# A change to a kernel

A Trainium2 kernel in Tile. Each change is traced through the code before it is run; then its result is given, and at the end why.

## The inputs

From the reference program:

~~~python
D_MODEL = 1024
BATCH = 1
SEQ = 512
DEPTH = 1
GRID_W = 64
HEAD_DIM = 64
NA_HEADS = 8
NA_KH_MAX = 8
NA_KW = 16
NA_QBLK = 16
NA_BAND = 2 * NA_KW
NA_W = NA_HEADS * HEAD_DIM
GQA_HEADS = 8
GQA_KV_HEADS = 2
GQA_QBLK = 128
ROPE_THETA = 10000.0
GQA_Q_W = GQA_HEADS * HEAD_DIM
GQA_KV_W = GQA_KV_HEADS * HEAD_DIM
MEM_TOKENS = 256
MEM_HEADS = 4
MEM_HEAD_DIM = 128
MEM_W = MEM_HEADS * MEM_HEAD_DIM
N_BRANCH = 3
BRANCH_WIDTH = 512
GATE_W = N_BRANCH * D_MODEL
IN_W = 3 * NA_W + GQA_Q_W + 2 * GQA_KV_W + MEM_W + GATE_W
N_EXPERTS = 16
EC_CAPACITY_FACTOR = 2
D_FF_EXPERT = 1024
LN_EPS = 1e-5
RMS_EPS = 1e-6
DN_ALPHA = (2 * DEPTH) ** 0.25
DN_BETA = (8 * DEPTH) ** -0.25
NEG_INF = -1e30
kernel_name = "hybrid_natten_gqa_mem_ec_moe_deepnorm"
_drawn_inputs = setup_inputs
def setup_inputs(seed: int = 0) -> dict:
    key = jax.random.key(seed)
    ks = jax.random.split(key, 20)
    def nrm(k, shape, scale):
        return jax.random.normal(k, shape, jnp.float32) * scale
    return {
        "x": nrm(ks[0], (BATCH, SEQ, D_MODEL), 1.0),
        "mem": nrm(ks[1], (BATCH, MEM_TOKENS, D_MODEL), 1.0),
        "w_in": nrm(ks[2], (DEPTH, D_MODEL, IN_W), D_MODEL ** -0.5),
        "b_gate": nrm(ks[3], (DEPTH, GATE_W), 0.1),
        "na_rpb": nrm(ks[4], (DEPTH, NA_HEADS, 2 * NA_KH_MAX - 1, 2 * NA_KW - 1), 0.05),
        "gqa_q_gain": 1.0 + nrm(ks[5], (DEPTH, HEAD_DIM), 0.1),
        "gqa_k_gain": 1.0 + nrm(ks[6], (DEPTH, HEAD_DIM), 0.1),
        "w_mem_kv": nrm(ks[7], (DEPTH, D_MODEL, 2 * MEM_W), D_MODEL ** -0.5),
        "w_branch": nrm(ks[8], (DEPTH, N_BRANCH, BRANCH_WIDTH, D_MODEL), BRANCH_WIDTH ** -0.5),
        "w_out": nrm(ks[9], (DEPTH, D_MODEL, D_MODEL), D_MODEL ** -0.5 * DN_BETA),
        "ln1_g": 1.0 + nrm(ks[10], (DEPTH, D_MODEL), 0.1),
        "ln1_b": nrm(ks[11], (DEPTH, D_MODEL), 0.02),
        "w_router": nrm(ks[12], (DEPTH, D_MODEL, N_EXPERTS), D_MODEL ** -0.5),
        "w_gate_up": nrm(ks[13], (DEPTH, N_EXPERTS, D_MODEL, 2 * D_FF_EXPERT), D_MODEL ** -0.5),
        "w_down": nrm(ks[14], (DEPTH, N_EXPERTS, D_FF_EXPERT, D_MODEL), D_FF_EXPERT ** -0.5 * DN_BETA),
        "ln2_g": 1.0 + nrm(ks[15], (DEPTH, D_MODEL), 0.1),
        "ln2_b": nrm(ks[16], (DEPTH, D_MODEL), 0.02),
    }
def setup_inputs(seed=0):
    import zlib
    import numpy as np
    out = dict(_drawn_inputs(seed))
    spreads = {}
    factors = {'b_gate': 8.0,
     'na_rpb': 26.693,
     'gqa_q_gain': 8.0,
     'gqa_k_gain': 8.0,
     'ln1_b': 2.799,
     'ln2_b': 2.869}
    for name, (base, spread) in spreads.items():
        noise = np.random.default_rng([zlib.crc32(name.encode()), seed]).standard_normal(out[name].shape)
        drawn = base * np.exp(spread * noise) if base else spread * noise
        out[name] = __import__('jax').numpy.asarray(drawn.astype(out[name].dtype))
    for name, factor in factors.items():
        out[name] = (out[name] * factor).astype(out[name].dtype)
    return out
~~~

## The kernel

This version passes the check below. Parts that the changes do not touch are left out, as marked.

~~~python
import math
from contextlib import ExitStack
import concourse.bass as bass
import concourse.tile as tile
from concourse import mybir
from concourse.masks import make_identity
from concourse._compat import with_exitstack
F32 = mybir.dt.float32
F32R = mybir.dt.float32r
F16 = mybir.dt.float16
I32 = mybir.dt.int32
AF = mybir.ActivationFunctionType
# ... lines 13 to 15 left out
P = 128
D = 1024
S = 512
KD = 8
NT = 4
# ... lines 21 to 37 left out
def _blocks():
# ... lines 39 to 46 left out
    blocks, i, r = [], 0, 0
# ... lines 48 to 64 left out
def layer_kernel(ctx: ExitStack, tc: tile.TileContext, xt, xn, first0, wu, bgate, rpb, gains, wrt,
# ... lines 66 to 68 left out
    def dump(name, ap):
        if name in dbg:
            nc.sync.dma_start(dbg[name], ap)
    cp = ctx.enter_context(tc.tile_pool(name="cp", bufs=1))
    rp = ctx.enter_context(tc.tile_pool(name="rp", bufs=1))
    sp = ctx.enter_context(tc.tile_pool(name="sp", bufs=4))
    ps = ctx.enter_context(tc.tile_pool(name="ps", bufs=1, space=PSUM))
    ctx.enter_context(tc.manual_schedule())
    def R(tag, shape, name, dt=F32, bufs=None):
        return rp.tile(shape, dt, name=name, tag=tag, bufs=bufs)
    PS_BUFS = {"mm": 3, "S": 2, "T": 2, "Y": 1}
    def PB(tag, name, shape=(P, 512)):
        return ps.tile(list(shape), F32, name=name, tag=tag, bufs=PS_BUFS[tag])
    def small(shape, name, dt=F32, bufs=2):
        return sp.tile(shape, dt, name=name, tag=name, bufs=bufs)
    def hi_lo(hi, lo, src, ref=None):
        nc.scalar.copy(hi, src)
        hi = hi if ref is None else ref
        nc.vector.tensor_tensor(lo, src, hi.bitcast(F32), op=ALU.subtract)
# ... lines 88 to 94 left out
    def rsqrt_col(var, scale):
        v, hv, y, a = (small([P, 1], n) for n in ("rq_v", "rq_h", "rq_y", "rq_a"))
        nc.gpsimd.tensor_scalar(v, var, scale, LN_EPS, op0=ALU.mult, op1=ALU.add)
# ... lines 98 to 104 left out
    att = []
    def twin(tag):
        if tag not in twins:
            if tag == "raw":
                t = R("raw", [P, 2, 1024], "raw_twin")
            else:
                if not att:
                    att.append(R("Q7", [P, 4, 1024], "att_twin"))
                t = att[0][:, 0:2] if tag == "P" else att[0][:, 2:4]
            twins[tag] = [t, 0]
        t = twins[tag]
        t[1] += 1
        return t[0][:, (t[1] - 1) % 2]
    def both_pt(pattern, **kw):
# ... lines 119 to 134 stand in the diff
        def __init__(self):
            self.nd = 0
            self.ns = 0
            self.used = 0
            self.raw = {}
            self.hl = {}
        def _dma(self):
            i = self.nd
            if 2 <= i < 10:
                if i in (2, 6):
                    self.wide = R("Q4" if i == 2 else "Q5", [P, 4, 1024], f"raw{i}")
                t = self.wide[:, (i - 2) % 4]
            else:
                t = twin("raw")
# ... lines 149 to 151 left out
            for f in after.pop(i, ()):
                f()
        def _split(self):
# ... lines 155 to 157 left out
            raw = self.raw.pop(i)
# ... lines 159 to 163 left out
            hi_lo(hi, lo, raw)
            self.hl[i] = (hi, lo)
            self.ns += 1
        def prefetch(self, n=2):
            while self.ns < min(N_UNITS, self.used + n):
                self._split()
            while self.nd < min(N_UNITS, self.ns + self.AHEAD_DMA):
                self._dma()
        def take(self, n=1):
            while self.ns < self.used + n:
                self._split()
            r = [self.hl.pop(self.used + j) for j in range(n)]
            self.used += n
            return r
    after = {}
    ws = Stream()
    fr = R("Q2", [P, 4096], "first")
    fh = R("M", [P, 4096], "firsth", F32R)
    fl = R("Q6", [P, 4096], "firstl", F32R)
# ... lines 183 to 189 left out
    class Mem:
        def __init__(self, t):
            self.t = t
# ... lines 193 to 196 left out
    xh = R("G0", [P, KD, S], "xh", F32R)
    xl = R("G1", [P, KD, S], "xl", F32R)
# ... lines 199 to 203 left out
    ws.nd = 2
# ... lines 205 to 209 left out
    ws.hl[0] = ws.hl[1] = None
    ws.ns = 2
    def split_x(c):
        hi_lo(xh[:, 2 * c:2 * c + 2], xl[:, 2 * c:2 * c + 2], xr[:, 2 * c:2 * c + 2])
    ident = cp.tile([P, P], F32, name="ident")
# ... lines 215 to 255 left out
    def t_unit(acc, u, rh, rl, low_last=False):
# ... lines 257 to 266 left out
    def n_chunk(acc, us, ah, al, m, hooks={}):
        c = slice(m * P, (m + 1) * P)
        for k in range(KD):
            hooks.get(k, lambda: None)()
            h = us[k // 4][0].rearrange("p (k c) -> p k c", k=4)[:, k % 4]
            lo = us[k // 4][1].rearrange("p (k c) -> p k c", k=4)[:, k % 4]
# ... lines 273 to 275 left out
    def wide_part(acc, u, kp, ah, al, m):
        c = slice(m * P, (m + 1) * P)
        h, lo = (x.rearrange("p (k c) -> p k c", k=2) for x in u)
        for k in range(2):
            kk = 2 * kp + k
            nc.tensor.matmul(acc, ah[:, kk, c], h[:, k], start=(kk == 0), stop=False)
            nc.tensor.matmul(acc, ah[:, kk, c], lo[:, k], start=False, stop=False)
            nc.tensor.matmul(acc, al[:, kk, c], h[:, k], start=False, stop=(kk == KD - 1))
    def first_rows(accs):
        for k in range(2):
            for m in range(2):
                nc.tensor.matmul(accs[m], mem_at(fr, k)[:, m * P:m * P + P], first_w(fr, k), start=(k == 0), stop=False)
        for k in range(2, 4):
            for a, b in ((fh, fh), (fl, fh), (fh, fl)):
                for m in range(2):
                    nc.tensor.matmul(accs[m], mem_at(a, k)[:, m * P:m * P + P], first_w(b, k), start=False, stop=False)
    def late_rows(accs, u, kp):
        h, lo = (x.rearrange("p (k c) -> p k c", k=2) for x in u)
        for a, b in ((memh, h), (meml, h), (memh, lo)):
            for k in range(2):
                for m in range(2):
                    nc.tensor.matmul(accs[m], a[:, 2 * kp + k, m * P:m * P + P], b[:, k], start=False,
                                     stop=(kp == 3 and k == 1 and b is lo))
    ST = {}
    def g_mem():
        zz = R("Q3", [P, 4, 1024], "mkvzs")
        ST["A5"] = zz[:, 0:2]
# ... lines 303 to 310 stand in the diff
            acc = PB("mm", f"mk{h}")
            t_unit(acc[:, :256], u, memh, meml)
            split_x(h)
            yield
            nc.vector.tensor_copy(mk[:, h], acc[:, :256])
        def q_item(h):
            u, = ws.take()
            ws.prefetch()
            acc = PB("mm", f"qm{h}")
            t_unit(acc, u, xh, xl)
            yield
            nc.scalar.activation(qm[:, h], acc, AF.Copy, scale=1.0 / math.sqrt(128.0))
        def v_items():
            accs = [PB("mm", f"mv{m}") for m in range(2)]
            ws.take(2)
            for a, b in ((1536, 2304), (2304, 3072), (3072, 4096)):
                first_split(a, b)
            first_rows(accs)
            yield
            for kp in range(2, 4):
                ws.prefetch(1)
                if kp == 3:
                    hi_lo(*(t[:, :1536].rearrange("p (k c) -> p k c", k=2)[:, :, :256] for t in (fh, fl, fr)))
                    ws.prefetch(2)
                u, = ws.take()
                late_rows(accs, u, kp)
                yield
            for m in range(2):
                nc.scalar.copy(mv[:, m], accs[m])
        yield from v_items()
        for h in range(4):
            yield from k_item(h)
        for h in range(4):
            yield from q_item(h)
    bg = []
    def then(*fs):
        return lambda: [f() for f in fs]
    def rope_stages(q, zs, nh, which):
        nt, m0 = (NT, 0) if which else (2, 2 * q - 2)
        n = nt * nh
        z = zs.rearrange("p m (h f) -> p (m h) f", f=64)
# ... lines 352 to 358 stand in the diff
            nc.scalar.activation(sq, z, AF.Square)
        def s2():
            nc.vector.tensor_reduce(ss, sq, axis=AX.X, op=ALU.add)
            nc.vector.tensor_scalar(ss, ss, 1.0 / 64.0, RMS_EPS, op0=ALU.mult, op1=ALU.add)
            rsqrt(rs, ss, small([P, n], f"sh{n}", bufs=1), small([P, n], f"sa{n}", bufs=1))
        def s3():
            nc.vector.tensor_tensor(z, z, rs[:, :, None].to_broadcast([P, n, 64]), op=ALU.mult)
            nc.vector.tensor_tensor(z, z, gain_t[:, which, None, :].to_broadcast([P, n, 64]), op=ALU.mult)
        def s4():
            z2 = zs.rearrange("p m (h i two) -> p m h i two", i=32, two=2)
            u2 = sqf[:, :n * 64].rearrange("p (m h i two) -> p m h i two", m=nt, i=32, two=2)
            t2 = t.rearrange("p (m h i two) -> p m h i two", m=nt, i=32, two=2)
            d2 = zr.rearrange("p (m h i two) -> p m h i two", m=nt, i=32, two=2)
# ... lines 372 to 376 left out
            for i, op in enumerate((ALU.subtract, ALU.add)):
                nc.gpsimd.tensor_tensor(d2[:, :, :, :, i], t2[:, :, :, :, i], u2[:, :, :, :, i], op=op)
        def heads_T(pairs, each=True):
            tp = PB("mm", f"rT{q}{pairs[0]}", (P, len(pairs), nt, P))
            zc = zr.rearrange("p (m c) -> p m c", m=nt)
            for i, pair in enumerate(pairs):
                for m in range(nt):
                    nc.tensor.transpose(tp[:, i, m], zc[:, m, pair * P:(pair + 1) * P], ident)
            return [tp[:, i].rearrange("p m c -> p (m c)") for i in range(len(pairs))] if each else tp
        tk = []
        def sk(g):
            if g == 0:
                tk.extend(heads_T((0,)))
            src = tk[0][g * 64:g * 64 + 64]
            for o in (0, 64):
                nc.scalar.copy(khh[o:o + 64, g], src)
            for o in (0, 64):
                nc.vector.tensor_tensor(klo[o:o + 64, g], src, khh[o:o + 64, g].bitcast(F32), op=ALU.subtract)
        def sq_(g):
# ... lines 396 to 398 left out
            d = [ST["qs"][g].rearrange("p (i h) t -> p h i t", h=2)[:, h, :, m0 * P:(m0 + 2) * P] for h in range(2)]
            for h in range(2):
                nc.scalar.copy(d[h][hb:hb + 64], src[h])
            for h in range(2):
                nc.vector.tensor_tensor(d[h][lb:lb + 64], src[h], d[h][hb:hb + 64].bitcast(F32), op=ALU.subtract)
        khh, klo = ST["khh"], ST["klo"]
        if which:
            return [s1, s2, s3, s4, lambda: sk(0), lambda: sk(1)]
        return [s1, s2, s3, s4, lambda: sq_(0), lambda: sq_(1)]
    def g_gqa():
        kk = R("Q6", [P, 4, S], "kk", F32R)
# ... lines 410 to 421 stand in the diff
            ws.prefetch(2 if m == NT - 1 else 1)
# ... lines 423 to 433 stand in the diff
                    us += ws.take()
                    ws.prefetch(2 if kp < 2 else 3 - kp)
                for i in range(2):
                    wide_part(accs[i], us[kp], kp, xh, xl, 2 * q - 2 + i)
                if q == 2 and kp % 2:
                    ws.prefetch(1 + kp // 2)
                yield
            for i in range(2):
                nc.scalar.copy(zs[:, i], accs[i])
            rope.append(rope_stages(q, zs, 8, 0))
            if q == 1:
# ... lines 445 to 465 stand in the diff
        nc.sync.dma_start(vs[64:128], v[0:64, 1:4])
    def gate_piece(g, j, dst):
        u, = ws.take()
        ws.prefetch()
        acc = PB("mm", f"gate{g}{j}")
        t_unit(acc, u, xh, xl)
        return lambda: nc.scalar.activation(dst, acc, AF.Tanh, bias=bg_t[:, g * 8 + j:g * 8 + j + 1], scale=0.5)
    def proj_piece(u, jj, yh, yl, nm):
        acc = PB("mm", nm)
        h = u[0].rearrange("p (k c) -> p k c", k=4)[:, :, jj * P:(jj + 1) * P]
        lo = u[1].rearrange("p (k c) -> p k c", k=4)[:, :, jj * P:(jj + 1) * P]
        t_piece(acc, lambda k: h[:, k], lambda k: lo[:, k], yh, yl, 4)
        return acc
    def g_branch(g, first, pre=None):
        if first:
            ST["macc"] = R("M", [P, KD, S], "macc")
        macc = ST["macc"]
        for jp in range(4):
            th = []
            for jj in range(2):
                t = R("t", [P, S], f"th{g}{jp}{jj}", bufs=2)
                th.append(t)
                ev = gate_piece(g, 2 * jp + jj, t)
                yield
                ev()
            u, = ws.take()
            ws.prefetch()
            for jj in range(2):
                j = 2 * jp + jj
                acc = proj_piece(u, jj, *ST[f"y{g}"], f"pr{g}{j}")
                yield
                if first:
                    nc.vector.scalar_tensor_tensor(macc[:, j], th[jj], 1.0, acc, op0=ALU.add, op1=ALU.mult)
                else:
                    tmp = R("tmp", [P, S], f"tm{g}{j}", bufs=2)
                    nc.vector.scalar_tensor_tensor(tmp, th[jj], 1.0, acc, op0=ALU.add, op1=ALU.mult)
                    nc.gpsimd.tensor_tensor(macc[:, j], macc[:, j], tmp, op=ALU.add)
            if pre:
                yield from pre(jp)
    def g_na_qk(hp):
        if hp == 0:
            nq = R("Q1", [P, 6, S], "nqk", F32R)
            ST["nqk"], ST["nklo"] = nq[:, 0:4], nq[:, 4:6]
        st, klo = ST["nqk"], ST["nklo"]
        for i in range(2):
            u, = ws.take()
            ws.prefetch()
# ... lines 513 to 515 left out
            for h in range(2):
# ... lines 517 to 524 left out
                else:
# ... lines 526 to 528 left out
                    for o in (hb, lb):
                        nc.vector.tensor_tensor(klo[o:o + 64, h], src, k[o:o + 64].bitcast(F32), op=ALU.subtract)
    def g_na_gates():
        sg = R("Q4", [P, KD, S], "sg")
        ST["sg"] = sg
        for j in range(8):
            ev = gate_piece(0, j, sg[:, j])
            yield
            ev()
    def recip_norm(pt, sm, heads):
        rc = small([P, 2], "rc")
        nc.vector.reciprocal(rc, sm)
        for h in range(2):
            nc.vector.tensor_scalar(heads(h), heads(h), rc[:, h:h + 1], None, op0=ALU.mult)
    class MemUnit:
        def __init__(self, hp, m):
            self.hp, self.m = hp, m
        def S(self):
            self.s = PB("S", f"ms{self.hp}{self.m}", (P, 2, 256))
            for h in range(2):
                nc.tensor.matmul(self.s[:, h], ST["qmT"][:, 2 * self.hp + h, self.m * P:(self.m + 1) * P],
                                 ST["mkT"][:, 2 * self.hp + h], start=True, stop=True)
        def soft(self):
            self.p = twin("P")[:, :512].rearrange("p (h c) -> p h c", h=2)
            nm = small([P, 2], "nm")
            self.sm = small([P, 2], "sm")
            nc.vector.tensor_reduce(nm, self.s, axis=AX.X, op=ALU.max, negate=True)
            for h in range(2):
                nc.scalar.activation(self.p[:, h], self.s[:, h], AF.Exp, bias=nm[:, h:h + 1],
                                     accum_out=self.sm[:, h:h + 1])
        def norm(self):
            recip_norm(self.p, self.sm, lambda h: self.p[:, h])
        def T(self):
            self.t = PB("T", f"mt{self.hp}{self.m}", (P, 4, P))
            for i in range(4):
                nc.tensor.transpose(self.t[:, i], self.p[:, i // 2, (i % 2) * P:(i % 2 + 1) * P], ident)
        def tev(self):
            self.pt = twin("PT")[:, :512].rearrange("p (k c) -> p k c", k=4)
            nc.vector.tensor_copy(self.pt, self.t)
        def PV(self):
            self.y = PB("Y", f"my{self.hp}{self.m}", (P, 2, P))
            for h in range(2):
                hh = 2 * self.hp + h
                for kc in range(2):
                    nc.tensor.matmul(self.y[:, h], ST["mv"][:, kc, hh * P:(hh + 1) * P], self.pt[:, 2 * h + kc],
                                     start=(kc == 0), stop=(kc == 1))
        def yev(self):
# ... lines 576 to 581 stand in the diff
        def S(self):
            self.s = []
            for h in range(2):
                g = self.hp // 2
                tok = slice(self.m * P, (self.m + 1) * P)
                q = ST["qs"][g][:, 2 * (self.hp % 2) + h, tok]
                s = PB("S", f"gs{self.hp}{self.m}{h}")
                nc.tensor.matmul(s, q, ST["khh"][:, g], start=True, stop=False)
                nc.tensor.matmul(s, q, ST["klo"][:, g], start=False, stop=True)
                self.s.append(s)
        def soft(self):
            self.p = twin("P").rearrange("p (h c) -> p h c", h=2)
            self.sm = small([P, 2], "sm")
            nm = small([P, 2], "nm")
            for h in range(2):
                nc.vector.tensor_reduce(nm[:, h:h + 1], self.s[h], axis=AX.X, op=ALU.max, negate=True)
# ... lines 598 to 627 stand in the diff
            for c in range(8):
                p0 = bq * 64 + c
                nc.sync.dma_start(bf[p0:p0 + 57:8], bass.AP(
                    tensor=rpb.tensor, offset=rpb.offset + 2 * hp * 8 * 63 + 15 - 8 * bq - c,
                    ap=[[64 * 63, 8], [63, 16], [1, 48]]))
        if hp % 2 == 0:
            bm = R("Q4", [P, 2, 3, 256], f"bm{hp}")
        else:
            bm = ST["b01"][:, 2:4].rearrange("p a n -> p (a n)")[:, :1536].rearrange("p (h t n) -> p h t n", h=2, t=3)
        for ty in range(3):
            for h in range(2):
# ... lines 639 to 643 left out
        ST[f"bm{hp}"] = bm
    class NaUnit:
        BLK = (0, 1, 3, 4)
        def __init__(self, hp, cp2):
            self.hp, self.cp2 = hp, cp2
            self.id = f"{hp}{cp2}"
        def S(self):
            self.s = [PB("S", f"ns{self.id}{h}", (P, 2, 256)) for h in range(2)]
            for i in range(2):
                cb = 2 * self.cp2 + i
                k0 = self.BLK[cb] * 64
                q = [ST["nqk"][:, h, cb * P:(cb + 1) * P] for h in range(2)]
                for h in range(2):
                    nc.tensor.matmul(self.s[h][:, i], q[h], ST["nqk"][:, 2 + h, k0:k0 + 256], start=True, stop=False)
                for h in range(2):
                    nc.tensor.matmul(self.s[h][:, i], q[h], ST["nklo"][:, h, k0:k0 + 256], start=False, stop=True)
        def soft(self):
            self.p = twin("P").rearrange("p (h i c) -> p h i c", h=2, i=2)
            nm = small([P, 2, 2], "nm4")
            self.sm = small([P, 2, 2], "sm4")
            bm = ST[f"bm{self.hp}"]
            for h in range(2):
                nc.vector.tensor_tensor(self.p[:, h], self.s[h], bm[:, h, self.cp2:self.cp2 + 2], op=ALU.add)
                nc.vector.tensor_reduce(nm[:, h], self.p[:, h], axis=AX.X, op=ALU.max, negate=True)
                for i in range(2):
                    nc.scalar.activation(self.p[:, h, i], self.p[:, h, i], AF.Exp, bias=nm[:, h, i:i + 1],
                                         accum_out=self.sm[:, h, i:i + 1])
        def norm(self):
            rc = small([P, 2, 2], "rc4")
            nc.vector.reciprocal(rc, self.sm)
            for h in range(2):
                for i in range(2):
                    nc.vector.tensor_scalar(self.p[:, h, i], self.p[:, h, i], rc[:, h, i:i + 1], None, op0=ALU.mult)
        def T(self):
            self.t = [PB("T", f"nt{self.id}{h}", (P, 4, P)) for h in range(2)]
            for h in range(2):
                for i in range(2):
                    for kc in range(2):
                        nc.tensor.transpose(self.t[h][:, 2 * i + kc], self.p[:, h, i, kc * P:(kc + 1) * P], ident)
        def tev(self):
            self.pt = twin("PT").rearrange("p (h k c) -> p h k c", h=2, k=4)
            nc.vector.tensor_copy(self.pt[:, 0], self.t[0])
            nc.scalar.copy(self.pt[:, 1], self.t[1])
        def PV(self, nxt):
            self.y = PB("Y", f"ny{self.id}", (P, 4, P))
            for cb in range(4):
                pt = (self, nxt)[cb // 2].pt
                for kc in range(2):
                    if cb in (0, 3):
                        vt = ST["v_na"][:, (0, 0, 0, 2)[cb] + kc]
                    else:
                        vt = ST["v_shift"][:, cb - 1 + kc]
                    for h in range(2):
                        hh = 2 * self.hp + h
                        nc.tensor.matmul(self.y[h * 64:h * 64 + 64, cb], vt[:, hh * 64:hh * 64 + 64],
                                         pt[:, h, 2 * (cb % 2) + kc], start=(kc == 0), stop=(kc == 1))
        def yev(self):
            yh, yl = ST["y0"]
# ... lines 702 to 712 stand in the diff
                return False
            if u:
                u.S()
            two = len(b or ()) == 2
            if two:
                b[0].PV(b[1])
            if a:
                a.T()
            if b and isinstance(b[0], MemUnit):
                b[0].PV()
                two = True
            if u:
                u.soft()
            if a:
                a.tev()
            if u:
                u.norm()
            if two:
                b[0].yev()
# ... lines 732 to 737 left out
    at = Attn()
    def run(gen, every=0.0, delay=0):
        acc = -every * delay
        for _ in gen:
            acc += every
            while acc >= 1.0:
                acc -= 1.0
                at.step()
            if bg:
                bg.pop(0)()
    class Ring:
        def __init__(self):
            self.blocks = _blocks()
            self.n = self.row = 0
            self.t, self.at, self.home = {}, {}, {}
            self.busy = set()
            self.free_at_end = []
        def load(self):
            tag, h, keys = self.blocks[self.n]
            n = len(keys)
            src = wx[self.row:self.row + P * n].rearrange("(p j) (h c) -> p (j h) c", j=n, h=2)
            if tag[0] == "X":
# ... lines 760 to 770 left out
                self.at[key] = (tag, 0)
# ... lines 772 to 778 left out
            for j, key in enumerate(keys):
                t = [full[:, 2 * j + i] for i in range(2)]
                self.t[key] = t
                self.at[key] = (tag, h + j)
# ... lines 783 to 785 left out
        def upto(self, n):
            while self.n < min(n, len(self.blocks)):
# ... lines 788 to 790 left out
        def get(self, *key):
            return self.t.pop(key)
        def done(self, *key):
            tag, h = self.at[key]
            self.busy.discard((tag, h))
            if self.n == len(self.blocks):
                if not self.busy & {(tag, 0), (tag, 1)}:
                    self.free_at_end.append(tag)
                return
            while self.n < len(self.blocks):
                tag, h, keys = self.blocks[self.n]
# ... lines 802 to 804 left out
    ring = Ring()
    for i in range(4):
        after[N_UNITS - 14 + 2 * i] = [lambda: ring.more(4)]
    vs_t = R("VS", [P, 2, 1024], "ropesq")
    run(g_mem())
    dump("mkT", ST["mkT"])
    ym = R("Q1", [P, 8, S], "ym", F32R)
    ST["y2"] = (ym[:, 0:4], ym[:, 4:8])
    at.add([MemUnit(hp, m) for hp in range(2) for m in range(NT)])
    run(g_gqa(), 0.85)
    at.drain()
# ... lines 816 to 830 stand in the diff
    def between(jp):
        while at.units:
            at.step()
        if jp < 3:
            na_bias(jp + 1)
            yield from g_na_qk(jp + 1)
            at.add([NaUnit(jp + 1, i) for i in range(2)])
    run(g_branch(1, False, between), 0.5)
    wtmp = R("bf", [P, 6, 64], "wtmp")
    wb_t = wtmp[:, 0:2].rearrange("p a (k e) -> p (a k) e", e=NEXP)
    ones_f = wtmp[:, 2:4].rearrange("p a b -> p (a b)")
# ... lines 842 to 853 left out
    def router_sums():
        wps.append(PB("mm", "wps")[:, :2 * NEXP])
# ... lines 856 to 860 left out
    bg.extend([lambda: None, router_scale, lambda: None, router_sums, router_centre])
    run(g_na_gates(), 1.0)
    at.drain()
    dump("ynh", ST["y0"][0].bitcast(F32))
    dump("macc", ST["macc"])
    rt, rt1 = (R("t", [P, 8, 64], n, bufs=2) for n in ("rt", "rt1"))
# ... lines 867 to 875 left out
    mp = [R(tag, [P, 2, KD, 256], f"mp{i}", F32R) for i, tag in enumerate(("G1", "G0"))]
    macc = ST["macc"]
    def g_na_proj():
        late = []
        for jp in range(4):
            u, = ws.take()
            for jj in range(2):
# ... lines 883 to 885 left out
                tmp = R("tmp", [P, S], f"tm0{j}", bufs=2)
# ... lines 887 to 996 left out
    def r_back(m, copy=nc.scalar.copy):
# ... lines 998 to 1017 left out
    def wo_part(acc, m, u, kp, c, n, ks=(0, 1)):
        h, lo = (x.rearrange("p (k c) -> p k c", k=2) for x in u)
        mh, ml = (mp[m // 2][:, i, :, (m % 2) * P:(m % 2 + 1) * P] for i in range(2))
        for k in ks:
            kk = 2 * kp + k
# ... lines 1023 to 1025 left out
    accs = [PB(("mm", "mm", "mm", "S")[m], f"wo{m}") for m in range(NT)]
    for kp in range(4):
# ... lines 1028 to 1033 left out
    us = ws.take(2)
# ... lines 1035 to 1038 left out
        acc = PB("S", f"woc{m}{c}")
        for kp in range(4):
# ... lines 1041 to 1198 left out
    GU, HT, YP = {}, {}, {}
# ... lines 1200 to 1242 left out
    def down(e):
# ... lines 1244 to 1272 left out
        yh, yl = YP[pr]
# ... lines 1274 to 1325 left out
        for mp in range(2):
# ... lines 1327 to 1330 left out
        for mp in range(2):
            a = acc_half(mp, h)
            nc.vector.scalar_tensor_tensor(a, a, DN_ALPHA / X_SCALE, g, op0=ALU.mult, op1=ALU.mult)
        for mp in range(2):
            a = acc_half(mp, h)
            nc.vector.scalar_tensor_tensor(a, b, DN_ALPHA, a, op0=ALU.mult, op1=ALU.add)
    def combine(pr, half):
        yh, yl = YP[pr]
# ... lines 1339 to 1449 left out
    def own_norm(e, y, t):
        s6 = small([P, 6], "own_s", bufs=1)
        mv, ev = (small([P, 3], n, bufs=1) for n in ("own_m", "own_e"))
# ... lines 1453 to 1602 left out
def _perm(a):
    return a.reshape(8, 8, 8, -1).swapaxes(0, 1).reshape(512, -1)
def _down_slots(w):
    import numpy as np
    a = w.reshape(NEXP, 4, 2, 128, 1024).swapaxes(2, 3).reshape(NEXP, 4, 128, 2048).copy()
    return a
def _expert_rows(wgu, wdn):
    import numpy as np
    dn = _down_slots(wdn)
    unit = {"gu": lambda e, k: wgu[e, k * P:(k + 1) * P], "dn": lambda e, k: dn[e, k]}
    return np.concatenate([np.stack([unit[t](e, k) for t, e, k in keys], 1).reshape(-1, 2048) for _, _, keys in _blocks()])
# ... lines 1614 to 1629 left out
def _prep(inp):
    import numpy as np
    f = np.float32
    x = np.asarray(inp["x"])[0]
    xp = _perm(x)
    w_in = np.asarray(inp["w_in"])[0]
    w_mem = np.asarray(inp["w_mem_kv"])[0]
    w_br = np.asarray(inp["w_branch"])[0]
    w_out = np.asarray(inp["w_out"])[0]
    def tu(w, c):
        return w[:, c:c + 128].reshape(8, 128, 128).swapaxes(0, 1).reshape(128, 1024)
    def nu(w, c, h):
        return w[h * 512:(h + 1) * 512, c:c + 256].reshape(4, 128, 256).swapaxes(0, 1).reshape(128, 1024)
# ... lines 1643 to 1649 stand in the diff
    units = [wide(w_mem, 512, kp) for kp in range(4)] + mk(0) + mk(1) + mk(2) + mk(3) + qm(0) + qm(1) + qm(2) + qm(3)
    units += [nu(w_in, 2048, h) for h in range(2)]
    units += [wide(w_in, 1536, kp) for kp in range(4)]
    for jp in range(4):
        units += [gate(2, 2 * jp), gate(2, 2 * jp + 1), pu(2, jp)]
    units += [wide(w_in, 1024, kp) for kp in range(4)]
    qk = lambda hp: [tu(w_in, hp * 128), tu(w_in, 512 + hp * 128)]
    units += qk(0)
    for jp in range(4):
        units += [gate(1, 2 * jp), gate(1, 2 * jp + 1), pu(1, jp)]
        if jp < 3:
            units += qk(jp + 1)
    units += [gate(0, j) for j in range(8)]
    units += [pu(0, jp) for jp in range(4)]
    units += [wide(w_out, o * 512, kp) for o in range(2) for kp in range(4)]
    assert len(units) == N_UNITS
# ... lines 1666 to 1671 left out
    csn = csn.reshape(4, 128, 2, 32).swapaxes(0, 1)
# ... lines 1673 to 1681 left out
    before = (orig[:, None] <= orig[None, :]).astype(np.float16)
# ... lines 1683 to 1686 left out
    memt = np.asarray(inp["mem"])[0].T.reshape(8, 128, 256).swapaxes(0, 1)
    return {
        "xt": xp.T.reshape(8, 128, 512).swapaxes(0, 1),
        "xn": xp.reshape(4, 128, 1024).swapaxes(0, 1),
        "first0": np.concatenate([np.concatenate([memt[:, :4], np.concatenate(units[:2], 1).reshape(128, 4, 512)], -1).reshape(128, 3072),
                                  memt[:, 4:].reshape(128, 1024)], 1),
        "wu": np.stack(units),
        "bgate": np.asarray(inp["b_gate"])[0].reshape(24, 128).T,
# ... lines 1695 to 1704 left out
def kernel(**inputs):
# ... lines 1706 to 1711 left out
    for name in _ORDER:
        a = np.ascontiguousarray(prep[name])
        arrays[f"in_{name}"] = a
        args.append(nc.dram_tensor(f"in_{name}", a.shape, mybir.dt.from_np(a.dtype), kind="ExternalInput").ap())
    args.append(nc.dram_tensor("out_0", (128, 4, 1024), F32, kind="ExternalOutput").ap())
# ... lines 1717 to 1721 left out
~~~

## The check

Each version is built for the chip and then run in the instruction-level simulator with its race detector on. The run must end, and the outputs must be finite and agree with the reference within bounds. A version can fail by a data race, a semaphore race, a deadlock, NaN or inf, wrong values, a read of memory that it has not written, or a refusal by the build. The simulator fills memory that was never written with NaN and refuses most reads of bytes that still belong to an earlier tile. Tile gives a tile its slot at its first write; tiles of one tag take their slots in the order in which the code first writes them, while other ready work may be reordered; a deadlock over slots is found when the kernel is built.

## Change 1, to the kernel above

~~~diff
--- before.py
+++ after.py
@@ -119,16 +119,15 @@
         assert twins["PT"][1] % 2 == 0
         return twins["PT"][0].rearrange(pattern, **kw)
     los = R("Q9", [P, 4, 1024], "los", F32R)
-    NQ, NV = 14, 30
-    wide_v = {}
+    NQ = 14
+    wide_v = []
     def home(i):
-        for n, tag in ((NQ, "M"), (NV, "Q3")):
-            if n + 2 <= i < n + 4:
-                if n not in wide_v:
-                    wide_v[n] = R(tag, [P, 4, 1024], f"whl{n}", F32R)
-                j = 2 * (i - n - 2)
-                return wide_v[n][:, j], wide_v[n][:, j + 1]
-        i = (i - 2 * (i >= NQ + 4) - 2 * (i >= NV + 4)) % 3
+        if NQ + 2 <= i < NQ + 4:
+            if not wide_v:
+                wide_v.append(R("M", [P, 4, 1024], "whl", F32R))
+            j = 2 * (i - NQ - 2)
+            return wide_v[0][:, j], wide_v[0][:, j + 1]
+        i = (i - 2 * (i >= NQ + 4)) % 3
         return los[:, 3] if i == 2 else R("hi", [P, 1024], f"whi{i}", F32R, bufs=2), los[:, i]
     class Stream:
         AHEAD_DMA = 2
@@ -303,8 +302,9 @@
         ST["A6"] = zz[:, 2:4]
         mk = ST["A5"][:, 0].rearrange("p (h t) -> p h t", h=4)
         mv = ST["A6"][:, 0].rearrange("p (m f) -> p m f", m=2)
-        qm = R("Q2", [P, 4, S], "qmT")
-        ST.update(mkT=mk, mv=mv, qmT=qm)
+        qz = R("Q2", [P, 8, S], "qmz")
+        qm = qz[:, :4]
+        ST.update(mkT=mk, mv=mv, qmT=qm, zr=qz[:, :4], zs=[qz[:, 4 + 2 * i:6 + 2 * i].rearrange("p a s -> p (a s)") for i in range(2)])
         def k_item(h):
             u, = ws.take()
             ws.prefetch()
@@ -352,7 +352,7 @@
         sqf, t = ST["rope"]
         sq = sqf[:, :n * 64].rearrange("p (g f) -> p g f", f=64)
         t = t[:, :n * 64]
-        zr = ST["zr"][:, q % 2, :n * 64]
+        zr = ST["zr"].rearrange("p (a b) s -> p a (b s)", a=2)[:, q % 2] if q else ST["kz"]
         ss = small([P, n], f"ss{n}", bufs=1)
         rs = small([P, n], f"rs{n}", bufs=1)
         def s1():
@@ -410,12 +410,13 @@
         qs = R("Q4", [P, 8, S], "qs", F32R)
         ST["b01"] = b01 = R("Q5", [P, 4, 1024], "ropevg")
         b1t = b01[:, 2:4]
-        vg = b1t[:, 0, :512].rearrange("p (m f) -> p m f", m=NT)
-        ST.update(khh=kk[:, 0:2], klo=kk[:, 2:4], vg=vg, qs=(qs[:, 0:4], qs[:, 4:8]),
-                  rope=(vs_t[:, 0], b1t[:, 1]), zr=b01[:, 0:2])
+        vg = R("tmp", [P, NT, P], "vg", bufs=2)
+        vr = b1t.rearrange("p a (j f) -> p (a j) f", f=P)
+        ST.update(khh=kk[:, 0:2], klo=kk[:, 2:4], vr=vr, qs=(qs[:, 0:4], qs[:, 4:8]), ptC=b01[:, 0:2],
+                  rope=(vs_t[:, 0], vs_t[:, 1]), kz=R("tmp", [P, 512], "kz", bufs=2))
         rope = []
         us = ws.take(2)
-        zs = ST["A6"][:, 1, :512].rearrange("p (m c) -> p m c", m=NT)
+        zs = ST["zs"][0][:, :512].rearrange("p (m c) -> p m c", m=NT)
         for m in range(NT):
             acc = PB("mm", f"gk{m}")
             n_chunk(acc[:, :256], us, xh, xl, m)
@@ -423,11 +424,14 @@
             yield
             nc.scalar.copy(zs[:, m], acc[:, :P])
             nc.scalar.copy(vg[:, m], acc[:, P:256])
+        for i in range(4):
+            for r in range(4):
+                nc.sync.dma_start(vr[32 * i:32 * i + 32].rearrange("p (m r) f -> p m r f", r=4)[:, :, r], vg[32 * r:32 * r + 32])
         rope.append(rope_stages(0, zs, 2, 1))
         bg.extend(rope[0][:5])
         us = []
         for q in (1, 2):
-            zs = ST["A5" if q % 2 else "A6"][:, 1].rearrange("p (m c) -> p m c", m=2)
+            zs = ST["zs"][q % 2].rearrange("p (m c) -> p m c", m=2)
             accs = [PB("mm", f"gq{q}{i}") for i in range(2)]
             for kp in range(4):
                 if q == 1:
@@ -445,21 +449,20 @@
                 a = rope[1]
                 bg.extend([then(a[0], rope[0][5])] + a[1:4])
         b = rope[2]
-        bg.extend([lambda: None, lambda: None, a[4], b[0], a[5], b[1], b[2], b[3], lambda: None, lambda: None, b[4], b[5]])
+        bg.extend([lambda: None, lambda: None, then(a[4], b[0]), b[1], b[2], b[3], lambda: None, b[4], a[5], lambda: None, b[5]])
     def g_na_v():
-        v = ST["b01"][:, 0:2].rearrange("p a (b f) -> p (a b) f", f=S)
+        v = R("Q6", [P, NT, S], "v_na")
         ST["v_na"] = v
-        us = ws.take(4)
-        ws.prefetch(0)
+        accs = [PB("mm" if m else "T", f"nv{m}") for m in range(NT)]
+        for kp in range(4):
+            u, = ws.take()
+            ws.prefetch()
+            for m in range(NT):
+                wide_part(accs[m], u, kp, xh, xl, m)
+                if m % 2:
+                    yield
         for m in range(NT):
-            acc = PB("mm", f"nv{m}")
-            for kp in range(4):
-                wide_part(acc, us[kp], kp, xh, xl, m)
-                if kp == 1 and m:
-                    ws.prefetch((0, 1, 1, 2)[m])
-                if kp % 2:
-                    yield
-            nc.scalar.copy(v[:, m], acc)
+            nc.scalar.copy(v[:, m], accs[m])
         vs = R("VS", [P, 3, S], "v_shift")
         ST["v_shift"] = vs
         nc.sync.dma_start(vs[0:64], v[64:128, 0:3])
@@ -576,6 +579,12 @@
             yh, yl = ST["y2"]
             d = (slice(None), slice(2 * self.hp, 2 * self.hp + 2), slice(self.m * P, (self.m + 1) * P))
             hi_lo(yh[d], yl[d], self.y)
+    def recip_both(p, sm):
+        rc = small([P, 2], "rc")
+        nc.vector.reciprocal(rc, sm)
+        nc.vector.tensor_scalar(p[:, 0], p[:, 0], rc[:, 0:1], None, op0=ALU.mult)
+        nc.scalar.activation(p[:, 1], p[:, 1], AF.Copy, scale=rc[:, 1:2])
+    PT = []
     class GqaUnit:
         def __init__(self, hp, m):
             self.hp, self.m = hp, m
@@ -598,30 +607,66 @@
                 nc.scalar.activation(self.p[:, h], self.s[h], AF.Exp, bias=nm[:, h:h + 1],
                                      accum_out=self.sm[:, h:h + 1])
         def norm(self):
-            recip_norm(self.p, self.sm, lambda h: self.p[:, h])
-        def T(self):
-            self.t = []
-            for h in range(2):
-                t = PB("T", f"gt{self.hp}{self.m}{h}", (P, 4, P))
-                for kc in range(4):
-                    nc.tensor.transpose(t[:, kc], self.p[:, h, kc * P:(kc + 1) * P], ident)
-                self.t.append(t)
-        def tev(self):
-            self.pt = twin("PT").rearrange("p (h k c) -> p h k c", h=2, k=4)
-            nc.vector.tensor_copy(self.pt[:, 0], self.t[0])
-            nc.scalar.copy(self.pt[:, 1], self.t[1])
-        def PV(self, nxt):
-            self.y = PB("Y", f"gy{self.hp}{self.m}", (P, 2, 256))[:, 0]
-            kvh = self.hp // 2
-            pt = both_pt("p u (h k c) -> p h k u c", h=2, k=4)
-            for kc in range(4):
-                for h in range(2):
-                    nc.tensor.matmul(self.y[h * 64:h * 64 + 64], ST["vg"][:, kc, kvh * 64:kvh * 64 + 64],
-                                     pt[:, h, kc], start=(kc == 0), stop=(kc == 3))
+            recip_both(self.p, self.sm)
+        def blocks(self, parts):
+            if not PT:
+                att_pt = att[0][:, 2:4].rearrange("p a b -> p (a b)")
+                pc = ST["ptC"].rearrange("p a b -> p (a b)")
+                for t, n in ((R("Q3", [P, 4096], "ptA"), 8), (att_pt, 4), (pc, 4)):
+                    PT.append((t.rearrange("p (j u q) -> p j u q", j=n, q=32), n))
+            u = 8 * (self.hp % 2) + 2 * self.m
+            j0 = 0
+            for i, (t, n) in enumerate(PT):
+                if i in parts:
+                    nc.vector.transpose(t[:, :, u:u + 2].rearrange("p j h q -> p h j q"),
+                                        self.p.rearrange("p h (j q) -> p h j q", q=32)[:, :, j0:j0 + n])
+                j0 += n
+    class GqaValues:
+        def __init__(self, g):
+            self.g = g
+        def part(self, parts):
+            if 0 in parts:
+                self.y = [PB(t, f"gy{self.g}{i}")[:, :256] for i, t in enumerate(("T", "T", "Y", "mm"))]
+            j = 0
+            for i, (t, n) in enumerate(PT):
+                for k in range(n):
+                    if i in parts:
+                        for c in range(2):
+                            for r in range(4):
+                                q = slice(32 * r, 32 * r + 32)
+                                nc.tensor.matmul(self.y[r][c * 64:c * 64 + 64], ST["vr"][q, j, self.g * 64:self.g * 64 + 64],
+                                                 t[q, k, 8 * c:8 * c + 8].rearrange("p u q -> p (u q)"),
+                                                 start=(j == 0), stop=(j == 15))
+                    j += 1
         def yev(self):
-            yh, yl = ST["y1"]
-            d = (slice(None), self.hp, slice(self.m * P, (self.m + 2) * P))
-            hi_lo(yh[d], yl[d], self.y)
+            for r in (3, 0, 1, 2):
+                yh, yl = (t[:, 2 * self.g:2 * self.g + 2].rearrange("p h (m r q) -> p m h r q", r=4, q=32)[:, :, :, r]
+                          for t in ST["y1"])
+                hi_lo(yh, yl, self.y[r].rearrange("p (m h q) -> p m h q", m=NT, h=2))
+    def gqa_plan():
+        us = [GqaUnit(2 * g + c, 2 * mp + i) for g in range(2) for mp in range(2) for c in range(2) for i in range(2)]
+        y = [GqaValues(g) for g in range(2)]
+        wait = []
+        def unit(u, *mid):
+            u.S()
+            for f in mid:
+                f()
+            u.soft()
+            if wait and len(mid) == 0:
+                wait.pop(0).blocks((0, 1, 2))
+            u.norm()
+            wait.append(u)
+        def two(parts):
+            for u in wait:
+                u.blocks(parts)
+        plan = [lambda u=u: unit(u) for u in us[:9]]
+        plan.insert(4, lambda: None)
+        plan.append(lambda: unit(us[9], lambda: y[0].part((0,))))
+        plan.append(lambda: (y[0].part((1, 2)), two((0,))))
+        plan.append(lambda: (us[10].S(), y[0].yev(), two((1, 2)), wait.clear(), us[10].soft(), us[10].norm(), wait.append(us[10])))
+        plan += [lambda u=u: unit(u) for u in us[11:]]
+        plan.append(lambda: wait.pop(0).blocks((0, 1, 2)))
+        return plan, lambda: (y[1].part((0, 1, 2)), y[1].yev())
     def na_bias(hp):
         bf = R("bf", [P, 2, 8, 48], f"bf{hp}")
         for bq in range(2):
@@ -702,11 +747,14 @@
             hi_lo(yh[:, self.hp], yl[:, self.hp], self.y.rearrange("p b c -> p (b c)"))
     class Attn:
         def __init__(self):
-            self.units = []
+            self.units, self.plan = [], []
             self.pipe = [None, None]
         def add(self, us):
             self.units += us
         def step(self):
+            if self.plan:
+                self.plan.pop(0)()
+                return True
             u = self.units.pop(0) if self.units else None
             a, b = self.pipe
             if u is None and a is None and b is None:
@@ -816,15 +864,14 @@
     dump("ymh", ST["y2"][0].bitcast(F32))
     yg = R("Q2", [P, 8, S], "yg", F32R)
     ST["y1"] = (yg[:, 0:4], yg[:, 4:8])
-    at.add([GqaUnit(hp, m) for mp in range(2) for hp in range(4) for m in (2 * mp, 2 * mp + 1)])
-    bg.extend([lambda: None, lambda: None])
+    at.plan, gqa_end = gqa_plan()
     run(g_branch(2, True), 1.0, 4)
     run(g_na_v(), 1.0)
     at.drain()
+    gqa_end()
     na_bias(0)
     run(g_na_qk(0))
     at.add([NaUnit(0, i) for i in range(2)])
-    dump("vg", ST["vg"]); dump("v_na", ST["v_na"])
     dump("ygh", ST["y1"][0].bitcast(F32))
     yn = R("Q3", [P, 8, S], "yn", F32R)
     ST["y0"] = (yn[:, 0:4], yn[:, 4:8])
@@ -1643,7 +1690,8 @@
     def wide(w, c, kp):
         return w[kp * 256:(kp + 1) * 256, c:c + 512].reshape(2, 128, 512).swapaxes(0, 1).reshape(128, 1024)
     def pu(g, jp):
-        return w_br[g][:, jp * 256:(jp + 1) * 256].reshape(4, 128, 256).swapaxes(0, 1).reshape(128, 1024)
+        w = w_br[g].reshape(2, 2, 2, 64, 1024).swapaxes(1, 2).reshape(512, 1024) if g == 1 else w_br[g]
+        return w[:, jp * 256:(jp + 1) * 256].reshape(4, 128, 256).swapaxes(0, 1).reshape(128, 1024)
     gate = lambda g, j: tu(w_in, 2816 + g * 1024 + j * 128)
     mk = lambda h: [tu(w_mem, h * 128)]
     qm = lambda h: [tu(w_in, 2304 + h * 128)]
~~~

### Trace

1. Hunks in order.
 - `home`: the second wide home (NV, tag Q3) goes.
 - `g_mem`: Q2 becomes `qz` [P,8,512], holding qmT and `zr` in 0:4 and two `zs` halves in 4:8.
 - `rope_stages`: `zr` is half `q % 2` of `qz[:, :4]`, or `kz` for q=0.
 - `g_gqa`: `vg` and `kz` take tag tmp, 16 DMAs fill `vr` in `b01[:,2:4]`, rope scratch is both halves of `vs_t`, and `bg` is reordered.
 - `g_na_v`: v moves to Q6, with four accumulators in T, mm, mm, mm.
 - GQA units: DVE block transposes go into PT (Q3, the Q7 half, `b01[:,0:2]`), and values go into T, T, Y, mm.
 - `Attn.plan`, the driver lines, and `pu` for g=1.

2. Homes. Units 30 to 33 are the v weights. The old code took four at once. The new loop takes one and prefetches two, so three are live on three homes. For 30..34, (i-2)%3 gives 1,2,0,1,2. The split for unit used+2 writes the home of the unit just finished, whose matmuls (m=0..3) were already issued. Closed by `u, = ws.take()` followed by `ws.prefetch()`.

3. `zr` aliases qmT. Can a rope stage overwrite qmT before a MemUnit reads it? `run(g_gqa(), 0.85)` has 4 + 8 = 12 yields. Steps fall at yields 2,3,4,5,6,8,9,10,11,12, so the eighth `MemUnit.S` is at yield 10. `bg` pops rope0 s1..s4 at yields 5..8, sk(0) at 9, then(a0, sk(1)) at 10, a1 at 11 and a2 at 12. a3, the first writer of `zr`, is left for the next run, after `at.drain()`. Closed by that count.

4. `zs`. K uses half 0, last read by its s4 at yield 8. q=1 uses half 1. q=2 writes half 0 after yield 12. `kz` has 8*64 = 512 columns and `zr` halves have 1024 = 16*64, so both fit. `kz` is read by the transposes at yield 9, and both tmp tiles are finished before `g_branch(1)`. Scratch `vs_t[:,1]` has no other printed user, and v_shift (VS) is first written long after rope ends.

5. `bg` in `g_branch(2)`, one item per yield: 1 a3, 2 and 3 empty, 4 (a4,b0), 5 b1, 6 b2, 7 b3, 8 empty, 9 b4, 10 a5, 11 empty, 12 b5. With delay 4, plan steps start at yield 5, and a step precedes the pop. us[0] (g0, m=0) at yield 5 needs a4 (4). us[4] (g0, m=2) is plan item 6, yield 10, and needs b4 (9). us[8] (g1, m=0) at yield 14 needs a5 (10). us[12] comes later than b5 (12). b3 writes half 0 while a5 still needs half 1, which is disjoint. All q data is written before it is read.

6. V layout. `vr[32i+k, 4m+r] = vg[32r+k, m]`, so block j=4m+r holds keys 32j..32j+31, replicated in each quadrant. Source and destination are both [32,4,128]. The partition stays in dim 0. All 16 DMAs follow the four `vg` copies.

7. Transposes. `nc.vector.transpose` turns each 32x32 block within its partition quadrant: t[32r+key, j, u+h, query]. The Trainium skill states that the DVE transpose works in 32x32 blocks, SBUF to SBUF. Input and output views are both [P,2,n,32]. Sizes are 8*16*32 = 4096, then 2048 and 2048, which match. u = 8c+2m+h covers 0..15 over the eight units of one g.

8. Matmuls. lhsT is [32,64] at partitions 32r, rhs is [32,256] on the same partitions, and output is partitions 64c..64c+63. Could four row tiles collide? The PSUM page of the Trainium skill says different row tiles must not write one bank together. `enumerate(("T","T","Y","mm"))` gives each r its own tile, hence its own bank. The two c groups lie in different quadrants, so their `start` flags do not clear each other. Start is at j=0 and stop at j=15, also across `part((0,))` and `part((1,2))`.

9. Plan order. There are 9+1+3+5+1 = 19 items. Item 10 (us[8]) emits the blocks of us[7], completing g0. Item 11 reads PT[0], leaving us[8] and us[9] in the two P twins. Item 12 reads PT[1] and PT[2], then writes only PT[0] for g1. Item 13 evacuates y[0], writes PT[1] and PT[2] after those reads, and only then reuses a P twin in `us[10].soft()`. Items 14 to 18 are ordinary and item 19 empties `wait`. No overwrite comes before its reader.

10. Is kk (Q6) finished before v_na is written? The branch gives 12 steps and `g_na_v` 8 (two yields per kp), 20 in all against 19 items. The last `S` is item 18, before the final copies into v. Closed.

11. PSUM at the seam. Items 11 and 12 fall at branch yields 15 and 16, so y[0] holds T, T, Y and one mm when `g_na_v` begins. `nv0` wants a T before `y[0].yev()` appears in the code (item 13, at the first yield). Does that lock? PE waits for T at nv0. The release needs `yev` on ScalarE and VectorE, whose input matmuls were issued at items 11 and 12, ahead of nv0 on PE. Between them those engines hold the last branch evacuation, weight splits and two((0,)), none needing nv0 or later PE work. `us[10].S()` sits behind nv0 on PE but yev does not read it, and soft comes after yev. The wait is therefore finite if other engines' ready work may proceed, which the stated scheduling allows. nv1 finds an mm free. nv2 and nv3 come after yev, which drains r=3 (mm) first. No `bg` item is left to want mm. `gqa_end` runs after the nv copies, so its tags are free.

12. Q2. yg is first written at item 13, after b5's last read of `zr` at yield 12. Q3: zz is dead after the drain, and ptA is finished by `gqa_end` before yn. Q4 and `b01[:,2:4]` are reused by biases only after `gqa_end`. Q6 now lives through the NA work. Whether the expert ring takes Q6 early lies in omitted lines, so nothing is concluded from it.

13. Values. The head is 4g+2c+h, at partitions 64c. `yev` writes chunk 2g+h at token 128m+32r+q, matching the (m h q) columns. `pu` reshapes rows to (g,c,h,64) and swaps c and h, so chunk 2g+h holds c*64+d. The two agree. `recip_both` scales the second head on ScalarE with a [P,1] pointer scale, which the Trainium skill's ScalarE page allows.

14. No fault stands. The riskiest access is nv0's first write to tag T before `yev` in code order. It closes on `y[0].yev()` depending only on matmuls already issued. The remaining doubt is that wait's treatment by the slot allocator and the unseen users of Q6. The forecast is a pass.

Verdict before the run: it passes the check (chance of passing: 75 in 100).

### Result

The version passed the check.

## Why change 1 passed

A near version read memory that it had not written, or went out of bounds:

~~~text
RuntimeError: Attempt to read data for sbuf tensor qs_450 (id: 40) accessed memory that's potentially conflicting with
  - raw2_81 (line 78, id: 13)
~~~

From that version to this one:

~~~diff
--- before.py
+++ after.py
@@ -661,4 +661,5 @@
                 u.blocks(parts)
         plan = [lambda u=u: unit(u) for u in us[:9]]
+        plan.insert(4, lambda: None)
         plan.append(lambda: unit(us[9], lambda: y[0].part((0,))))
         plan.append(lambda: (y[0].part((1, 2)), two((0,))))
~~~

The tightest place is the hand-timed race in code order between `at.plan` and `bg`. `run(g_branch(2, True), 1.0, 4)` makes the first plan step at yield 5, and each yield steps the plan before popping `bg`. One leftover stage `a[3]` plus the `bg.extend` in `g_gqa` puts `b[4]`, which is `sq_(0)` for q=2, at yield 9. It writes tokens 256 to 511 of `ST["qs"][0]`. `us[4]` is the first unit to read them (g=0, m=2). With `plan.insert(4, lambda: None)` it is plan item 6, at yield 10, after the write.

The near version lacks that line, so `us[4]` is item 5, at yield 9, and its `S` is written just before `b[4]`. Those columns of `qs` are then unwritten, and the bytes still belong to the tile it replaces on tag Q4. The message names both: `qs_450` read, `raw2_81` conflicting, the latter being the stream's `raw{i}` tile with i=2. That it was `us[4]` is likely, since the message gives no reading instruction.

The deciding rule comes from the code and the message: a reader placed before its writer gets no dependency on it. The later units have slack: `us[8]` comes at yield 14 against `a[5]` at 10, and `us[12]` follows `b[5]` at 12.

On a chip. No chip run of this version is shown, and a pass in the simulator leaves that open.

The trace in hindsight. The forecast was right. Step 5 decided it: it put `us[4]` at "plan item 6, yield 10" and found that it "needs b4 (9)", a margin of exactly one yield, and that margin is what the near version lost. Recounted, the 12 yields of `g_gqa`, the eighth memory unit at yield 10, the 19 plan items and the 20 steps all hold. Step 14 named `nv0` on tag T as the riskiest access; the pass settles that slot wait for the build, and also the doubt over unseen users of Q6. Steps 11 and 12 rested partly on the allocator's treatment and on left-out lines.

To carry over. Where two hand-timed lists are popped once per yield, as `at.plan` and `bg` are here, number the yield of each writer and each first reader, including leftovers, the delay and which list goes first within a yield. Empty entries such as `lambda: None` can be the only thing that keeps a read behind its write.
